# A change to a kernel

A Trainium2 kernel in raw Bass. Each change is traced through the code before it is run; then its result is given, and at the end why.

## The inputs

From the reference program:

~~~python
D_MODEL = 1024
BATCH = 1
SEQ = 512
DEPTH = 1
DEC_BATCH = 8
DEC_SEQ = 1
PAST_LEN = 4096
PAGE_SIZE = 128
DH = 64
HA = 8
KVA = 2
GA = HA // KVA
IDX_H = 4
IDX_D = 64
IDX_TOPK = 256
HB = 8
KVB = 2
GB = HB // KVB
CMP_LEN = 32
CMP_STRIDE = 16
CMP_HID = 64
SLC_LEN = 64
SLC_N = 16
WINDOW = 512
MEM_TOK = 256
HM = 4
DHM = 128
N_BUCKETS = 32
MAX_DIST = 128
N_KEYS = 128
N_EXPERTS = N_KEYS * N_KEYS
PEER_HEADS = 8
PEER_DK = 128
PEER_TOPK = 16
MIX_W = 512
N_BRANCH = 3
Q_BLOCK = 128
SLC_Q_BLOCK = 32
PEER_BLOCK = 128
EPS = 1e-6
IN_SPLITS = (('q_a', HA * DH), ('kv_a', KVA * 2 * DH), ('q_idx', IDX_H * IDX_D), ('w_idx', IDX_H), ('k_idx', IDX_D), ('q_b', HB * DH), ('kv_cmp', KVB * 2 * DH), ('kv_slc', KVB * 2 * DH), ('kv_win', KVB * 2 * DH), ('g_nsa', HB * 3), ('q_m', HM * DHM))
IN_W = sum(n for _, n in IN_SPLITS)
kernel_name = 'hybrid_dsa_nsa_mem_peer_step'
~~~

The reference program's inputs, by name, type and shape:

~~~text
x_prompt: float32 [1, 512, 1024]
x_sample: float32 [8, 1, 1024]
mem_prompt: float32 [1, 256, 1024]
cache_a_kv: float32 [320, 128, 2, 2, 64]
cache_a_kidx: float32 [320, 128, 64]
cache_cmp_kv: float32 [320, 128, 2, 2, 64]
cache_slc_kv: float32 [320, 128, 2, 2, 64]
cache_win_kv: float32 [8, 512, 2, 2, 64]
cache_mem_kv: float32 [8, 256, 4, 2, 128]
page_table: int32 [8, 32]
ln_mix: float32 [1024]
w_in: float32 [1024, 2908]
g_qa: float32 [64]
g_ka: float32 [64]
g_qb: float32 [64]
g_kcmp: float32 [64]
g_kslc: float32 [64]
g_kwin: float32 [64]
g_qm: float32 [128]
g_km: float32 [128]
rel_table: float32 [32, 16]
w_cmp1: float32 [2, 32, 64, 64]
w_cmp2: float32 [2, 64, 64]
cmp_pe: float32 [2, 32, 64]
ln_mem: float32 [1024]
w_mem_kv: float32 [1024, 1024]
w_gate: float32 [1024, 3072]
w_branch: float32 [3, 512, 1024]
w_out: float32 [1024, 1024]
ln_ffn: float32 [1024]
w_pq: float32 [1024, 1024]
sub_keys: float32 [2, 128, 64]
u_tab: float32 [16384, 1024]
v_tab: float32 [16384, 1024]
~~~

## The kernel

This version passes the check below. Parts that the changes do not touch are left out, as marked.

~~~python
import math
from contextlib import ExitStack, contextmanager
import numpy as np
import concourse.bass as bass
from concourse import mybir
F32 = mybir.dt.float32
U32 = mybir.dt.uint32
I32 = mybir.dt.int32
ALU = mybir.AluOpType
ACT = mybir.ActivationFunctionType
AX = mybir.AxisListType.X
P = 128
D = 1024
KD = D // P
NPOOL = 320
SEQ, DB, PAST, PAGE = 512, 8, 4096, 128
NPAGE = PAST // PAGE
TP = SEQ // P
NT = TP + 1
ROWS = [P] * TP + [DB]
NCOL = SEQ + DB
DH, HQ, KV, GRP = 64, 8, 2, 4
IH, TOPA_P, TOPA_S = 4, 128, 256
STRIDE, HID = 16, 64
NCH_S, NCH_P = PAST // STRIDE, SEQ // STRIDE
NCMP_S, NCMP_P = NCH_S - 1, NCH_P - 1
OCT = 8
BLK, NBLK, NSEL = 64, PAST // 64, 16
WIN, MEM, HM, DHM = 512, 256, 4, 128
NB = 32
HP, NKEY, PTOP = 8, 128, 16
# ... lines 32 to 34 left out
Q_A, KV_A, Q_I, W_I, K_I = 0, 512, 768, 1024, 1028
Q_B, KV_C, KV_S, KV_W, G_N, Q_M, IN_W = 1092, 1604, 1860, 2116, 2372, 2396, 2908
# ... lines 37 to 46 left out
class Chain:
# ... lines 48 to 51 left out
        ins.then_inc(self.sem, 1)
        return self.n
    def need(self, count):
        self.eng.wait_ge(self.sem, count)
# ... lines 56 to 62 stand in the diff
LAST_MERGE, LAST_TURN, LAST_LINEAR, LAST_NORM, LAST_ROWS = 10, 3, 10, 6, 30
GATHERED, MIXED = 8, 25
SAMPLE_ROWS = 485
LANDING, BEHIND = 5, 3
# ... lines 67 to 73 stand in the diff
        return n >= HP * PTOP
    if m == SETTLE + 2:
        return False
    indexing = LAST_AT + RETRIEVE_LAST
    if NEXT_AT <= step < indexing or step < RETRIEVE_HALF and m % 2 or step < NEXT_AT and m % 4 == 0:
# ... lines 79 to 81 left out
def v_counts():
    by_dve = [adds_on_vector(n) for n in range(TP * HP * PTOP)]
# ... lines 84 to 113 left out
class Beside:
    def __init__(self, ended):
        self.ended, self.stages, self.before = ended, {name: [] for name in ENGINES}, 0
# ... lines 117 to 119 left out
    def stage(self, first, last, give_back, counted=True):
# ... lines 121 to 123 left out
    def advance(self, name, eng, step):
        while True:
            if self.now[name] is None:
# ... lines 127 to 132 left out
            work, at, first, last, counted = self.now[name]
            if first + at * (last - first) > step:
                return
            at = next(work, None)
            if at is None:
# ... lines 138 to 145 left out
class SideStage:
    def __init__(self, beside, first, last, give_back, counted):
        self.beside, self.first, self.last, self.taken = beside, first, last, 0
# ... lines 149 to 167 left out
    def __exit__(self, *error):
        clears, work = self.clears, self.sync_program
        if clears or work:
            def program(sp):
                for sem in clears:
                    sp.sem_clear(sem)
                yield from (work(sp) or ()) if work else ()
# ... lines 175 to 177 left out
class Kernel:
# ... lines 179 to 181 left out
        self.ctx = ExitStack()
        self.live = []
    def sem(self, name):
        live = self.live if self.beside is None else self.beside.live
# ... lines 186 to 193 left out
    def block(self, steps=1, apart=False):
        if self.beside is None:
# ... lines 196 to 235 left out
    def retire(self, sems):
        self.live = [s for s in self.live if all(s is not other for other in sems)]
        if self.aside is not None:
            self.aside.live = [s for s in self.aside.live if all(s is not other for other in sems)]
        self.beside.reuse(sems)
    def recycle(self):
        if self.beside is not None:
# ... lines 243 to 250 left out
    def ps(self, name, shape, ctx, dt=F32):
# ... lines 252 to 284 left out
    def norm_rows(self, tag, load, gain, rows, out_t, keep=None, space=None, steps=NORM):
        nc, ident = self.nc, self.ident
        nt = len(rows)
        ctx = ExitStack()
# ... lines 289 to 359 left out
    def linear(self, tag, xt, rows, weights, width, out, add=None, also=(), loaded=None, space=None, step=512, steps=LINEAR, ahead=()):
# ... lines 361 to 363 left out
        ctx = ExitStack()
        with ctx:
# ... lines 366 to 368 left out
            w_in = [self.sem(f"{tag}_w_in{b}") for b in range(2)] if loaded is None else loaded[1]
# ... lines 370 to 424 left out
    def norm_heads(self, tag, x, rows, groups, space=None, steps=1, after=None):
        nc = self.nc
        heads = sum(g[1] for g in groups)
        ctx = ExitStack()
        with ctx:
            nt = len(rows)
            sq, ss = space or (self.sb(f"{tag}_sq", [P, 512], F32, ctx), self.sb(f"{tag}_ss", [P, nt, heads], F32, ctx))
            chain, sums_done, root_done = (self.sem(f"{tag}_{n}") for n in ("chain", "sums", "root"))
# ... lines 433 to 470 left out
        ctx = ExitStack()
# ... lines 472 to 523 left out
    def build(self):
        nc, i, o = self.nc, self.i, self.o
        with self.ctx:
# ... lines 527 to 529 left out
            xT = self.sb("xn_t", [P, KD, NCOL])
# ... lines 531 to 533 left out
            o_all = self.o_all = self.sb("branch_rows_t", [P, 12 * SEQ])
# ... lines 535 to 543 left out
    def attention(self, ctx):
# ... lines 545 to 556 left out
        self.kc_t = self.sb("cmp_k_t", [P, DB, NCH_S], F32, ctx)
# ... lines 558 to 566 left out
        work = ExitStack()
# ... lines 568 to 580 left out
    def prepare(self, ctx):
        i = self.i
        lane = {name: Beside(self.sem(f"{name}_ended")) for name in ("tables", "rows", "first")}
        tables, rows, first = self.lanes = lane["tables"], lane["rows"], lane["first"]
# ... lines 585 to 592 left out
        with banks:
            banks.enter_context(self.nc.psum_tensor("bank_pad", [P, 4, 512], F32))
            self.beside = first
            with ExitStack():
                self.mixed_in = self.norm_rows("mix", self.xs, i["ln_mix"], ROWS, self.xT, steps=12,
                                               space=(rows_of(0), rows_of(NT * D), late[:, :D], late[:, D:2 * D], small[:, 8:]))
# ... lines 599 to 615 left out
        first.next_step = 45
# ... lines 617 to 623 left out
    def project(self, ctx, first):
        pr = self.pr = self.sb("proj", [P, NT, IN_W], F32, ctx)
        self.project_heads(pr)
    def store_and_turn(self):
        i, o, pr = self.i, self.o, self.pr
# ... lines 629 to 636 left out
    def project_heads(self, pr):
# ... lines 638 to 648 left out
        sq, first, sums = words[:, :512], 512, []
        for _, _, groups in chunks:
# ... lines 651 to 653 left out
        ctx = ExitStack()
        with ctx:
# ... lines 656 to 658 left out
            mm_done, even_out, odd_out, chain, sums_done, root_done = (self.sem(f"in_{n}") for n in ("mm", "even_out", "odd_out", "chain", "sums", "root"))
# ... lines 660 to 677 left out
            with self.block(62) as block:
# ... lines 679 to 701 left out
                def _(act):
                    def root(j):
                        act.wait_ge(sums_done, j + 1)
                        act.activation(sums[j], sums[j], ACT.Sqrt).then_inc(root_done, 1)
# ... lines 706 to 762 left out
    def keep_rows(self, pairs):
        pr, vals, w_idx, g_nsa = self.pr, self.vals, self.w_idx, self.g_nsa
# ... lines 765 to 767 left out
        ctx = ExitStack()
        with ctx:
# ... lines 770 to 782 left out
            with self.block(4, apart=True) as block:
                @block.gpsimd
                def _(pool):
                    pool.wait_ge(self.lanes[2].ended, self.compressed)
                    for t, r in enumerate(ROWS):
# ... lines 788 to 790 left out
                        pool.tensor_copy(w_idx[:r, t, :], pr[:r, t, W_I:W_I + IH]).then_inc(kept, 1)
                @block.scalar
                def _(act):
                    for t, r in enumerate(ROWS):
                        act.activation(g_nsa[:r, t, :], pr[:r, t, G_N:G_N + 3 * HQ], ACT.Sigmoid).then_inc(gated, 1)
# ... lines 796 to 807 left out
    def memory_rows(self, ss):
# ... lines 809 to 812 left out
        def space(first, shape):
# ... lines 814 to 816 left out
        first = KD * MEM + 2 * mt * D
        w = words[:, first:first + 2 * KD * 256].rearrange("p (b k n) -> p b k n", b=2, n=256)
        self.norm_rows("mem", [i["mem_prompt"][0, P * t:P * t + P, :] for t in range(mt)], i["ln_mem"], [P] * mt, mem_t,
                       space=(x, xn, early[:, :D], early[:, D:2 * D], ss[:, :mt]), steps=6)
        self.linear("mem_kv", mem_t, [P] * mt, i["w_mem_kv"], HM * 2 * DHM, mkv, space=w, step=256, steps=12)
        self.norm_heads("mem_heads", mkv, [P] * mt, [(0, HM, 2 * DHM, DHM, self.g128[:, 1, :])],
                        space=(early[:, :512], early[:, D:D + mt * HM].rearrange("p (t h) -> p t h", h=HM)), steps=4)
# ... lines 824 to 843 left out
        ctx = ExitStack()
# ... lines 845 to 939 left out
    def turn_heads(self, store):
        pr, ht, ident, less = self.pr, self.ht, self.ident, self.less
        batches = []
        for t, r in enumerate(ROWS):
            row = pr[:r, t, :]
            if t < TP:
                keys = [row[:, c0 + 128 * g:c0 + 128 * g + DH] for c0 in (KV_A, KV_S, KV_W) for g in range(KV)] + [row[:, K_I:K_I + DH]]
# ... lines 947 to 1002 left out
    def compress_prompt(self, turned, ps):
        ident, pr = self.ident, self.pr
# ... lines 1005 to 1020 left out
        chain, ct_mm, ct_done, hid_mm, hid_done, out_mm, kn_done, root_done, sq_sum, kt_mm = (self.sem(f"cp_{x}") for x in (
            "chain", "ct_mm", "ct", "hid_mm", "hid", "out_mm", "kn", "root", "sq_sum", "kt_mm"))
# ... lines 1023 to 1111 left out
    def compress_samples(self, tmp, wts, weights, part):
# ... lines 1113 to 1116 left out
        NBUF, HALF = 3, NCH_S // 2
        PAIRS = STRIDE // 2
        if True:
# ... lines 1120 to 1137 left out
            with self.block(COMPRESS) as block:
# ... lines 1139 to 1162 left out
                def _(pe):
# ... lines 1164 to 1185 left out
                    def second(u):
# ... lines 1187 to 1244 left out
                def _(dve):
# ... lines 1246 to 1263 left out
                    def keys(u):
# ... lines 1265 to 1293 left out
        ctx = ExitStack()
# ... lines 1295 to 1299 left out
    def bias_of(self, head, first, count, step=1):
        last = SEQ - 1 - first
        return self.bias_t[:, head, last - step * (count - 1):last + 1:step][:, ::-1]
    def select_prompt(self):
        nc, ht, w_idx, mask = self.nc, self.ht, self.w_idx, self.mask_a
        ctx = ExitStack()
        with ctx:
            pos = self.sb("ix_relu", [P, 4, SEQ], F32, ctx)
            work = mask
# ... lines 1309 to 1312 left out
            with nc.Block() as block:
                @block.sync
                def _(sp):
                    for n in (2, 3, 0, 1):
                        sp.dma_start(self.bias_t[:, 4 * n:4 * n + 4, :], bass.AP(self.s["bias_back"].tensor, 1 + 640 * 4 * n, [[1, P], [640, 4], [1, SEQ]])).then_inc(bias_in, 16)
# ... lines 1318 to 1354 left out
    def search(self, dve, chain, best):
# ... lines 1356 to 1374 left out
    def attend_prompt(self):
        nc, ht, ident = self.nc, self.ht, self.ident
        ctx = ExitStack()
# ... lines 1378 to 1385 left out
        def keys(u):
            kind, h, t = units[u]
            return {"c": min(NCMP_P, (P // STRIDE) * t + 7), "m": MEM}.get(kind, P * (t + 1))
        def parts(u):
            return [(k, min(P, keys(u) - P * k)) for k in range(-(-keys(u) // P))]
        with ctx:
# ... lines 1392 to 1404 left out
            N = n // 2
# ... lines 1406 to 1413 left out
            with nc.Block() as block:
# ... lines 1415 to 1520 left out
                def _(dve):
# ... lines 1522 to 1563 left out
                    search = self.search(dve, search_chain, best)
# ... lines 1565 to 1579 left out
    def sample_attention(self):
        words = self.side_space()
        wts = words[:, :2 * (STRIDE // 2) * P].rearrange("p (c r n) -> p c r n", c=2, n=P)
        part = words[:, 2 * (STRIDE // 2) * P:2 * (STRIDE // 2) * P + 2 * 2 * KV * NCH_S].rearrange("p (u c g n) -> p u c g n", u=2, c=2, g=KV)
        main = self.beside
        picked = ExitStack()
        with picked:
# ... lines 1587 to 1590 left out
            with tmp:
# ... lines 1592 to 1598 left out
                with ExitStack() as sk:
                    chosen = self.select_keys(sk, [(main.ended, indexed)])
# ... lines 1601 to 1613 left out
        self.part = self.sb("partition_no", [P, 1], I32, ctx)
        self.row_of = self.sb("chunk_rows", [P, 2 * DB], U32, ctx)
    def fill_constants(self):
        nc, i = self.nc, self.i
        own, group, heads = self.own_mask, self.group_of, self.heads_of
# ... lines 1619 to 1625 left out
        loaded, made, chain = self.sem("sc_loaded"), self.sem("sc_made"), self.sem("sc_chain")
# ... lines 1627 to 1667 left out
        done, chain = self.sem("qz_done"), self.sem("qz_chain")
# ... lines 1669 to 1684 left out
    def attend_samples(self, tag, nk, q0, qz, keys, values, acc, turned=True, waits=(), bias_t=None, bias=None, own=None, own_bias=0,
# ... lines 1686 to 1688 left out
        BH = DB * HQ
# ... lines 1690 to 1694 left out
        with tmp:
# ... lines 1696 to 1698 left out
            pr = self.sb(f"{tag}_p", [BH, nk + DB], F32, ctx)
# ... lines 1700 to 1724 left out
            with self.block(steps) as block:
                @block.tensor
                def _(pe):
                    def turn(u):
# ... lines 1729 to 1733 left out
                        pe.transpose(kt_ps[:, u % 2, :m], keys(b, j), ident[:m, :m]).then_inc(k_turned, 1)
# ... lines 1735 to 1761 left out
                    else:
                        for b in range(DB):
                            yield max(1.5 / steps, scoring * b / DB)
                            pe.matmul(l_ps[:, 0, :nk], qz[:, b, :], keys(b), start=(b == 0), stop=(b == DB - 1)).then_inc(scored, 1)
# ... lines 1766 to 1791 left out
                def _(act):
# ... lines 1793 to 1801 left out
                    act.activation(pr[:, :nk + nown], pr[:, :nk + nown], ACT.Exp, bias=mx[:], accum_out=sm[:]).then_inc(exp_done, 1)
                @block.vector
                def _(dve):
# ... lines 1805 to 1835 left out
                    dve.tensor_scalar(pr[:, :nk + nown], pr[:, :nk + nown], sm[:, 0:1], None, ALU.mult).then_inc(prob_done, 1)
# ... lines 1837 to 1854 left out
                    if out0 is not None:
                        for g in range(KV):
                            half, h0 = slice(DH * g, DH * g + DH), GRP * g + (1 - g)
# ... lines 1858 to 1860 left out
                        for g in range(KV):
                            half, h0 = slice(DH * g, DH * g + DH), GRP * g + g
# ... lines 1863 to 1870 left out
        outer, ctx = ExitStack(), ExitStack()
# ... lines 1872 to 1882 left out
    def sample_dsa(self, ctx, sl_rows, sl_bias, sl_bias_rows, qz, nsa, bank, phys, past_ix, is_new, placed):
# ... lines 1884 to 1900 left out
            self.attend_samples("cm_at", NCMP_S, HQ, qz, keys=lambda b: self.kc_t[:, b, :NCMP_S],
                                values=lambda b, j: self.vc[:min(P, NCMP_S - P * j), b, j].rearrange("p g d -> p (g d)"), acc=nsa, turned=False,
                                waits=lambda b: [queries], bias=self.bias_cmp, prob=prob, gate=self.gate_bh[:, 0:1], add=False, steps=CMP_AT, scoring=0.3)
# ... lines 1904 to 1908 left out
            chain, was_new, old_self, new_self = (self.sem(f"da_{n}") for n in ("chain", "was_new", "old_self", "new_self"))
# ... lines 1910 to 1955 left out
        ctx = ExitStack()
# ... lines 1957 to 2048 left out
    def select_keys(self, ctx, ready):
# ... lines 2050 to 2052 left out
        W = PAST // NSEG
        LOWEST = -3e38
        with banks:
            work = self.sb("sk_work", [P, W + 1], F32, ctx)
# ... lines 2057 to 2091 left out
            with self.block(SELECT) as block:
                @block.scalar
                def _(act):
                    for sem, value in ready:
                        act.wait_ge(sem, value)
                    act.dma_start(work[:, :W], bass.AP(s["score"].tensor, 0, [[W, NSEG], [PAST, DB], [1, W]])).then_inc(work_in, 16)
                    with nc.allow_non_contiguous_dma(reason="one score of each sample"):
                        act.wait_ge(padded, 1)
                        act.dma_start(work[P - DB:P, W:W + 1], self.new_score[:]).then_inc(work_in, 16)
# ... lines 2101 to 2132 left out
                def _(dve):
# ... lines 2134 to 2136 left out
                    dve.memset(work[:, W:W + 1], LOWEST).then_inc(padded, 1)
# ... lines 2138 to 2239 left out
    def sample_slc(self, rows, bias, bias_in, qz, nsa, windowed):
        i = self.i
        ctx = ExitStack()
        NG = DB * KV
        with ctx:
# ... lines 2245 to 2259 left out
            self.attend_samples("sl_at", NSEL * BLK, HQ, qz, keys=lambda b, j: kv[b][:, 0, j], values=lambda b, j: kv[b][:, 1, j], acc=nsa, waits=lambda b: [(kv_in[b], 16 * KV)],
                                bias=bias.rearrange("p (q i) -> p i q", i=OCT), own=1, own_bias=1, own_mask=self.own_mask, gate=self.gate_bh[:, 1:2],
                                add=True, behind=[windowed], out0=4, steps=SEL_AT, scoring=0.65)
    def compressed_space(self):
        return self.kc_t[:].rearrange("p b n -> p (b n)"), self.vc[:].rearrange("p b j g d -> p (b j g d)")
    def pick_blocks(self, prob, rows, bias_rows):
        BH, NG = DB * HQ, DB * KV
        ctx = ExitStack()
        with ctx:
            pad = self.sb("pb_pad", [BH, NCH_S + 1], F32, ctx)
            imp = self.sb("pb_imp", [BH, 2, NBLK], F32, ctx)
            work = self.sb("pb_work", [NG, NBLK], F32, ctx)
            best = self.sb("pb_best", [NG, 2, 8], F32, ctx)
            blk = self.sb("pb_blk", [NG, NSEL], U32, ctx)
            parts = self.sb("pb_parts", [NG, 2, NSEL], U32, ctx)
# ... lines 2275 to 2288 left out
            with self.block(8) as block:
# ... lines 2290 to 2304 left out
                def _(dve):
# ... lines 2306 to 2327 left out
                    c.link(dve.max_index(blk[:, 8:16], best[:, 1], work[:]))
# ... lines 2329 to 2333 left out
                    c.link(dve.tensor_scalar(parts[:, 0], blk[:], 1, None, ALU.logical_shift_right))
                    c.link(dve.tensor_scalar(parts[:, 1], blk[:], 1, None, ALU.bitwise_and))
                    c.link(dve.tensor_copy(pf[:], parts[:]))
# ... lines 2337 to 2349 left out
    def side_space(self):
        return self.xT[:].rearrange("p a b -> p (a b)")
    def sample_window(self, ctx, qz, nsa, queries, compressed, compared):
# ... lines 2353 to 2366 left out
        self.attend_samples("wi_at", WIN, HQ, qz, keys=lambda b: kt[:, b, :], values=lambda b, j: v[:, b, j].rearrange("p g d -> p (g d)"), acc=nsa,
                            turned=False, waits=lambda b: [queries, (rows_in, 32)], bias=self.bias_win, own=2, own_bias=1, own_mask=self.own_mask,
                            gate=self.gate_bh[:, 2:3], add=True, behind=compared, ctx=ctx, banks=banks[:], steps=WIN_AT, scoring=0.3)
        self.beside = lane
        return self.aside.ended, self.aside.before
    def sample_memory(self, ps, queries):
# ... lines 2373 to 2377 left out
        pr = words[:BH, BH * BH:BH * BH + MEM]
# ... lines 2379 to 2385 left out
        used, q_done, chain, soft_in, exp_done, prob_done, p_turned, p_out = (self.sem(f"me_{n}") for n in (
            "used", "q", "chain", "soft_in", "exp", "prob", "p_turned", "p_out"))
        def at(n):
            return 0.1 + 0.4 * n / DB if n < DB else 0.6 + 0.35 * (n - DB) / DB
        with self.block(MEMORY) as block:
# ... lines 2391 to 2400 left out
            def _(pe):
# ... lines 2402 to 2412 left out
                for j in range(mt):
                    last = pe.transpose(pt_ps[:, BH * j:BH * j + BH], pr[:, P * j:P * j + P], ident[:BH, :BH])
# ... lines 2415 to 2427 left out
            def _(act):
                yield 0.52
                act.wait_ge(soft_in, 1)
                act.activation(pr, l_ps, ACT.Exp, bias=mx, scale=DHM ** -0.5, accum_out=sm).then_inc(exp_done, 1)
            @block.vector
            def _(dve):
# ... lines 2434 to 2444 left out
                dve.tensor_scalar(pr, pr, sm, None, ALU.mult).then_inc(prob_done, 1)
# ... lines 2446 to 2452 left out
    def finish_samples(self, load_x, h, xf):
        tag, rows, x_t, o_t, i = "fs", [DB], self.x8_t, self.o8_t, self.i
        t_view = o_t[:, :KD]
        tmp = ExitStack()
        with tmp:
# ... lines 2458 to 2474 left out
            space = h, xf, words[:, :D], words[:, D:2 * D], self.sb(f"{tag}_ffn_ss", [P, 1], F32, tmp)
            self.norm_rows(f"{tag}_ffn", h, i["ln_ffn"], rows, t_view, keep=xf, space=space, steps=LAST_NORM)
# ... lines 2477 to 2484 left out
    def prompt_experts(self, h):
        ctx = ExitStack()
        with ctx:
            idx = self.e_idx = self.sb("e_idx", [P, TP, HP * PTOP], U32, ctx)
            gate = self.e_gate = self.sb("e_gate", [P, TP, HP * PTOP], F32, ctx)
            dots = self.sb("ex_dots", [P, TP, HP * PTOP], F32, ctx)
            coef = self.sb("ex_coef", [P, TP, HP * PTOP], F32, ctx)
# ... lines 2492 to 2496 left out
            keys = self.sb("pk_sk_t", [P, NKEY], F32, ctx)
            o_pairs = self.o_all[:].rearrange("p (a b) -> p a b", b=2 * D)
            fixed = [new_pairs[:, 0], new_pairs[:, 1], old_pairs[:, 0], old_pairs[:, 1]]
            sums = self.sb("pk_first_sum", [P, HP], F32, ctx)
            search = self.vals[:].rearrange("p a b c d -> p (a b c d)")
# ... lines 2502 to 2505 left out
            with moving:
                spare = self.sb("ex_early_pair", [P, 2, 2 * D], F32, moving)
                early = list(self.compressed_space()) + [spare[:, 0]]
                late = ExitStack()
                with late:
                    wg = [self.sb(f"fq_wg{n}", [P, KD, 512], F32, late)[:] for n in range(2)]
                    wb = self.sb("fq_wb", [P, 2, 4, 512], F32, late)
                    late_in = self.sem("fq_late_in")
                    work = ExitStack()
# ... lines 2515 to 2534 stand in the diff
                    self.aside.next_step = NEXT_AT
                    self.retrieve(second, [(0, (0, HP // 2))], RETRIEVE_NEXT)
                    self.beside = beside
                self.retire(loaded[0] + loaded[1])
                self.recycle()
# ... lines 2540 to 2548 stand in the diff
            self.sample_attention()
            work = ExitStack()
            with work:
                self.finish(work, keys)
            self.live += beside.live + beside.to_clear + self.aside.live
            self.beside = None
            self.mix_prompt(idx, gate, dots, coef, pair=pair, x=lambda t: self.xf_prompt[:, t], y=lambda t: y[:, t % 2], diag=diag, y_ps=y_ps,
                            chosen=chosen, beside=beside, aside=self.aside, merged=merged)
    def finish(self, ctx, keys):
# ... lines 2558 to 2561 left out
        self.expert_samples(h[:, 0], xf[:DB, 0, :], keys, self.iota32[:, :PTOP])
    def merge(self, tag, xT, oT, rows, mixed, also, weights, after=(), early=(), g_ps=None, sig=None, gate8=None, jobs=None, begun=0, late_in=None, settled=None):
        nc, i = self.nc, self.i
        nt, depth = len(rows), len(weights[0])
        ctx = ExitStack()
        samples = gate8 is not None
# ... lines 2568 to 2575 left out
        with ctx:
            wg, wb = weights
            ps8 = self.ps(f"{tag}_mg_ps8", [DB, 512], ctx) if samples else None
            g_ps = g_ps if g_ps is not None else self.ps(f"{tag}_mg_g_ps", [P, 2, 512], ctx)
# ... lines 2580 to 2585 left out
            with self.block(MERGE) as block:
# ... lines 2587 to 2619 left out
                def _(pe):
                    for u, (j, t) in enumerate(units):
# ... lines 2622 to 2639 left out
                        for k in range(KD):
                            last = pe.matmul(g_ps[:r, u % 2, :], xT[:, k, cols], wg[j % depth][:, k, :], start=(k == 0), stop=(k == KD - 1))
# ... lines 2642 to 2679 left out
    def merge_samples(self, tag, oT, mixed, also, wb, after):
        i = self.i
        ctx = ExitStack()
        jobs = [(q, c) for q in range(2) for c in range(3)]
        J = len(jobs)
        with ctx:
# ... lines 2686 to 2690 left out
            with self.block(LAST_MERGE) as block:
# ... lines 2692 to 2717 left out
                def _(dve):
                    ch = Chain(dve, chain)
                    for j, (q, c) in enumerate(jobs):
# ... lines 2721 to 2723 left out
                            dve.wait_ge(gate_in, 16)
                        dve.wait_ge(branch_mm, j + 1)
                        if c == 0:
                            ch.link(dve.tensor_tensor(m, gate8[:, j, :], u_ps[:, j, :], ALU.mult))
# ... lines 2728 to 2734 stand in the diff
        keys_t, iota_f = keys, self.iota32[:, :PTOP]
        if space:
            score_parts, words, ss = space
            v, ix, ixf = (words[:, HK * PTOP * n:HK * PTOP * (n + 1)].rearrange("p (h k) -> p h k", k=PTOP) for n in range(3))
            at = 3 * HK * PTOP
            fv, fp = (words[:, at + HP * PTOP * n:at + HP * PTOP * (n + 1)].rearrange("p (h k) -> p h k", k=PTOP) for n in range(2))
            at += 2 * HP * PTOP
# ... lines 2742 to 2744 left out
        else:
            sc = self.sb(f"{tag}_pk_score", [P, HK, NKEY], F32, ctx)[:]
# ... lines 2747 to 2749 left out
            cand = self.sb(f"{tag}_pk_cand", [P, HP, PTOP, PTOP], F32, ctx)[:]
            fv = self.sb(f"{tag}_pk_fv", [P, HP, PTOP], F32, ctx)
            fp = self.sb(f"{tag}_pk_fp", [P, HP, PTOP], U32, ctx)
            fa = self.sb(f"{tag}_pk_fa", [P, 2, HP, PTOP], U32, ctx)
            faf = self.sb(f"{tag}_pk_faf", [P, 2, HP, PTOP], F32, ctx)
            hot = self.sb(f"{tag}_pk_hot", [P, HP, PTOP, PTOP], F32, ctx)[:]
            sel = self.sb(f"{tag}_pk_sel", [P, 2, HP, PTOP], F32, ctx)
            ss = self.sb(f"{tag}_pk_sum", [P, HP], F32, ctx)
        parts = range(len(score_parts) if space else 2)
        def group(n, a):
# ... lines 2760 to 2766 stand in the diff
            "mm", "out", "taken", "tile", "chain", "diff", "exp"))
        c = Chain(None, chain)
        def scores(pe, n):
            t, r = n, rows[n]
            for a in parts:
# ... lines 2772 to 2775 left out
                for b in range(4):
                    for p in range(2):
                        half = slice(DH * p, DH * p + DH)
                        last = pe.matmul(s_ps[:r, 2 * a + p, b, :], q_t[half, 4 * a + b, P * t:P * t + r], keys_t[half, :],
# ... lines 2780 to 2782 left out
        def keep(act, n):
# ... lines 2784 to 2786 left out
            for a in parts:
                for p in range(2):
                    if group(n, a) < 0:
                        continue
# ... lines 2791 to 2797 stand in the diff
            act.activation(fv[:r, h], fv[:r, h], ACT.Exp).then_inc(exp_done, 1)
        def pick(dve, n, heads=(0, HP)):
            t, r = n, rows[n]
            c.eng = dve
            (h0, h1), m = heads, heads[1] - heads[0]
            h, hk = slice(h0, h1), slice(2 * h0, 2 * h1)
            scores_of = score_rows(h0, h1)
            cand_of, hot_of = (scores_of.rearrange("p k n -> p (k n)").rearrange("p (h a b) -> p h a b", a=PTOP, b=PTOP),) * 2 if space else (cand[:, h], hot[:, h])
# ... lines 2806 to 2827 left out
            dve.wait_ge(out_done, 2 * group(n, 0 if h1 <= HP // 2 else 1) + 2)
            yield from top16(2 * m, lambda k: scores_of[:r, k, :], v[:, hk], ix[:, hk])
            if h1 == HP:
# ... lines 2831 to 2853 left out
            cols = slice(PTOP * h0, PTOP * h1)
            first, second = (sel[:, a] for a in range(2))
            c.link(dve.scalar_tensor_tensor(out=flat(first), in0=flat(first), scalar=float(NKEY), in1=flat(second), op0=ALU.mult, op1=ALU.add))
            dve.tensor_copy(e_idx[:r, t0 + t, cols], flat(first)).then_inc(idx_done, 1)
# ... lines 2858 to 2860 left out
        def gate(dve, n, heads=(0, HP)):
            t, r = n, rows[n]
            h, m, done = slice(*heads), heads[1] - heads[0], turn_of(n, heads) + 1
            c.eng = dve
            dve.wait_ge(exp_done, done)
            c.link(dve.tensor_reduce(ss[:r, h], fv[:r, h], AX, ALU.add))
            c.link(dve.reciprocal(ss[:r, h], ss[:r, h]))
            dve.tensor_tensor(e_gate[:r, t0 + t, PTOP * heads[0]:PTOP * heads[1]].rearrange("p (h k) -> p h k", h=m), fv[:r, h],
# ... lines 2869 to 2875 stand in the diff
        xT, xf, t_view = self.xT, self.xf_prompt[:, 0], self.o_first[:, :KD]
        early, late = self.compressed_space()
        mixed = early[:, :D].rearrange("p (t n) -> p t n", t=1)
        junk, gb = late[:, :D], late[:, D:]
        held = len(self.live)
        ctx = ExitStack()
        with ctx:
# ... lines 2883 to 2891 left out
            q0, c0 = LATE_JOBS[0]
            q1, c1 = LATE_JOBS[1]
            self.merge("fp", xT[:, :, :P], self.o_first, [P], mixed, [(h[:, 0, :], self.xs[0])], weights=ring, g_ps=acc,
                       sig=junk.rearrange("p (a n) -> p a n", a=2),
                       early=[(gb, i["ln_ffn"].partition_broadcast(P), gain_in), (keys[:], i["sub_keys"], keys_in),
# ... lines 2897 to 2900 left out
            turns = [(mixed[:, 0], t_view), (xf, t_view), (mixed[:, 0], xT)]
            def ahead(n):
                return self.xf_prompt[:, n + 1, 512 * q0:512 * q0 + 512]
            with nc.Block() as block:
# ... lines 2905 to 2909 left out
                def _(pe):
# ... lines 2911 to 2940 left out
                    part["scores"](pe, 0)
                    for n in range(AHEAD):
                        cols = slice(P * (n + 1), P * (n + 2))
                        for k in range(KD):
                            last = pe.matmul(acc[:, n, :], xT[:, k, cols], wg[0][:, k, :], start=(k == 0), stop=(k == KD - 1))
# ... lines 2946 to 2951 left out
                def _(act):
# ... lines 2953 to 2962 left out
                    act.wait_ge(mm, 3)
                    act.copy(mixed[:, 0, :512], acc[:, 0, :]).then_inc(acc_out[0], 1)
                    out(2)
                    part["keep"](act, 0)
# ... lines 2967 to 2973 stand in the diff
                    def out(n):
                        dve.wait_ge(turned, 2 * n + 2)
                        dve.tensor_copy(turns[n][1][:, 4:8, :P], tr[:, 1]).then_inc(half_out[1], 1)
                    out(0)
# ... lines 2978 to 2986 left out
                    dve.wait_ge(mm, 4)
                    dve.tensor_copy(mixed[:, 0, 512:], acc[:, 1, :]).then_inc(acc_out[1], 1)
                    out(2)
                    def merge_ahead(n):
# ... lines 2991 to 3002 stand in the diff
    def merge_late(self, wg, wb, side, late_in, used):
        halves = side.rearrange("p (t n) -> p t n", n=D)
        out_in, pq_in = ([self.gather_sem(f"fq_{n}_in{b}") for b in range(2)] for n in ("out", "pq"))
        self.merge("fq", self.xT[:, :, P:SEQ], self.o_rest, [P] * (TP - 1), self.xf_prompt[:, 1:], [], weights=(wg, [wb[:, 1], wb[:, 0]]),
                   sig=halves[:, 0].rearrange("p (a n) -> p a n", a=2), gate8=halves[:DB, 1, :512], jobs=LATE_JOBS, begun=AHEAD, late_in=late_in,
# ... lines 3008 to 3012 left out
    def finish_late(self, part, wg, wb, side, y1, gb, loaded):
        nc, i, ident = self.nc, self.i, self.ident
        nt = TP - 1
        xT, xf, t_view = self.xT[:, :, P:SEQ], self.xf_prompt[:, 1:], self.o_rest[:, :KD]
        words = wg[1].rearrange("p k n -> p (k n)")
        queries = words[:, :nt * D].rearrange("p (t n) -> p t n", n=D)
        halves = side.rearrange("p (t n) -> p t n", n=D)
        h = [y1, halves[:, 0], halves[:, 1]]
# ... lines 3021 to 3023 left out
        ctx = ExitStack()
        with ctx:
# ... lines 3026 to 3035 left out
            def target(n, a):
                dst, t = (t_view, M.index(n)) if n in M else (t_view, X.index(n)) if n in X else (xT, Q.index(n))
                return dst[:, 4 * a:4 * a + 4, P * t:P * t + P]
            with self.block(LATE) as block:
# ... lines 3040 to 3056 left out
                def _(pe):
# ... lines 3058 to 3103 left out
                    part["scores"](pe, 0)
# ... lines 3105 to 3113 left out
                def _(act):
# ... lines 3115 to 3146 left out
                    part["keep"](act, 0)
# ... lines 3148 to 3214 left out
    def retrieve(self, part, pieces, steps, settled=None):
        size = [(heads[1] - heads[0]) / HP for _, heads in pieces]
        total = sum(size)
        begin = [sum(size[:k]) / total for k in range(len(pieces) + 1)]
        tiles = range(len(pieces)) if part["scored_beside"] else ()
        def ahead(k, share):
            return begin[k - 1] + share * (begin[k] - begin[k - 1]) if k else 0.0
        with self.block(steps) as block:
            if settled:
                @block.sync
                def _(sp):
                    yield 1.0
                    sp.wait_ge(*settled)
            if tiles:
                @block.tensor
                def _(pe):
                    for k in tiles:
                        yield ahead(k, 0.3)
                        part["scores"](pe, pieces[k][0])
            @block.scalar
            def _(act):
                for k, (n, heads) in enumerate(pieces):
                    if k in tiles:
                        yield ahead(k, 0.65)
                        part["keep"](act, n)
                    if k:
                        yield begin[k]
                        part["soft"](act, *pieces[k - 1])
                yield 1.0
                part["soft"](act, *pieces[-1])
            @block.vector
            def _(dve):
                for k, (n, heads) in enumerate(pieces):
                    moves = 9 * (heads[1] - heads[0]) * 2 - 4
                    for m, _ in enumerate(part["pick"](dve, n, heads)):
                        yield begin[k] + min(m / moves, 1.0) * (begin[k + 1] - begin[k])
                    yield begin[k + 1]
                    part["gate"](dve, n, heads)
    def mix_prompt(self, idx, gate, dots, coef, pair, x, y, diag, y_ps, chosen, beside, aside, merged):
        nc, i, ident, o = self.nc, self.i, self.ident, self.o
        SLOTS = HP * PTOP
        NS = TP * SLOTS
        pair_in, h_in, (dot_done, gelu_done, coef_done, diag_done, mix_done, acc_done, y_done) = self.mix_sems
        stored = [self.stores("y_even"), self.stores("y_odd")]
        by_dve, dve_upto, pe_upto = v_counts()
        pe_slots = [n for n in range(NS) if not by_dve[n]]
# ... lines 3261 to 3266 stand in the diff
            return pair(n)[:, :D]
        def v(n):
            return pair(n)[:, D:]
        with nc.Block() as block:
            @block.gpsimd
            def _(pool):
                for s in range(end):
                    beside.advance("gpsimd", pool, s - BEHIND)
# ... lines 3275 to 3282 stand in the diff
                            pool.wait_ge(dot_done, s - NBUF + 1)
                            if by_dve[s - NBUF]:
                                pool.wait_ge(acc_done, dve_upto[s - NBUF])
                            else:
# ... lines 3287 to 3292 left out
            def _(dve):
                def finish(t):
                    dve.wait_ge(mix_done, pe_upto[SLOTS * (t + 1) - 1])
                    dve.wait_ge(acc_done, dve_upto[SLOTS * (t + 1) - 1])
# ... lines 3297 to 3301 left out
                for s in range(end):
# ... lines 3303 to 3321 left out
                    if n >= 0 and n % SLOTS == SLOTS - 1:
                        finish(n // SLOTS)
# ... lines 3324 to 3326 left out
            def _(act):
# ... lines 3328 to 3331 left out
                for s in range(end):
# ... lines 3333 to 3335 left out
                    if 0 <= n < NS:
# ... lines 3337 to 3341 left out
                        act.activation(c, c, ACT.Copy, scale=gate[:, t, m:m + 1]).then_inc(coef_done, 1)
# ... lines 3343 to 3348 left out
                    if n >= 0 and n % SLOTS == SLOTS - 1:
                        t = n // SLOTS
# ... lines 3351 to 3353 left out
                    if n >= 0 and n % SLOTS == SLOTS - 1 and n // SLOTS + 2 < TP:
                        load(n // SLOTS + 2)
# ... lines 3356 to 3382 left out
    def expert_samples(self, y, xf, keys_t, iota_f):
        nc, i, ident = self.nc, self.i, self.ident
        N, HALF, AT = PTOP // 2, P // 2, P + DB
        ctx = ExitStack()
        with ctx:
            q = self.sb("es_q", [P, (HP + 1) * P], F32, ctx)
            sc = self.sb("es_score", [P, 2, NKEY], F32, ctx)
# ... lines 3390 to 3401 left out
            gate = self.sb("es_gate", [P, N], F32, ctx)
# ... lines 3403 to 3407 left out
            pairs = [own[:, n] for n in range(N - 4)] + [free[:, 2 * D * n:2 * D * n + 2 * D] for n in range(2)] + list(self.compressed_space())
# ... lines 3409 to 3415 left out
            (zeroed, q_done, same_done, scored, score_out, spread, x_out, chain, idx_done, top_done, exp_done, gate_done, dot_done, gelu_done, coef_done, diag_done,
             mix_done, y_done) = (self.sem(f"es_{n}") for n in (
                 "zeroed", "q", "same", "scored", "score_out", "spread", "x_out", "chain", "idx", "top", "exp", "gate", "dot", "gelu", "coef", "diag",
# ... lines 3419 to 3421 left out
            with self.block(LAST_ROWS) as block:
                @block.gpsimd
                def _(pool):
                    pool.memset(q[:], 0.0).then_inc(zeroed, 1)
                    for n in range(N):
                        yield at(GATHERED + 0.8 * n)
                        if n == 0:
                            pool.wait_ge(idx_done, 2)
# ... lines 3430 to 3432 left out
                def _(pe):
                    yield at(1)
                    pe.wait_ge(q_done, 2)
                    for p in range(2):
                        half = slice(DH * p, DH * p + DH)
                        for k in range(HP):
                            last = pe.matmul(s_ps[:, p, :NKEY], q[half, P * k:P * k + P], keys_t[half, :], start=(k == 0), stop=(k == HP - 1))
# ... lines 3440 to 3453 left out
                def _(act):
                    yield at(1.5)
                    act.wait_ge(scored, 1)
                    act.copy(sc[:], s_ps[:, :, :NKEY]).then_inc(score_out, 1)
# ... lines 3458 to 3464 left out
                    for n in range(N):
# ... lines 3466 to 3472 left out
                        act.activation(one, one, ACT.Copy, scale=gate[:, n:n + 1]).then_inc(coef_done, 1)
# ... lines 3474 to 3481 left out
                def _(dve):
# ... lines 3483 to 3525 left out
                    halves = [(slice(HALF * n, HALF * n + HALF), slice(N * n, N * n + N)) for n in range(2)]
                    for rows, cols in halves:
                        dve.tensor_copy(idx[rows, :], sel[rows, 0, cols]).then_inc(idx_done, 1)
# ... lines 3529 to 3532 left out
                    for rows, cols in halves:
                        dve.tensor_scalar(gate[rows, :], fv[rows, cols], total[rows, 0:1], None, ALU.mult).then_inc(gate_done, 1)
# ... lines 3535 to 3560 left out
def kernel(**inputs):
# ... lines 3562 to 3570 left out
    for name in _INS:
# ... lines 3572 to 3590 left out
        if name == "cache_mem_kv":
            a = a.reshape(DB, MEM // P, P, HM, 2, DHM)
            keys = _np.ascontiguousarray(a[..., 0, :].transpose(4, 0, 3, 1, 2)).reshape(DHM, DB * HM * MEM)
# ... lines 3594 to 3620 left out
~~~

## The check

Each version is built for the chip and then run in the instruction-level simulator with its race detector on. The run must end, and the outputs must be finite and agree with the reference within bounds. A version can fail by a data race, a semaphore race, a deadlock, NaN or inf, wrong values, a read of memory that it has not written, or a refusal by the build. The simulator fills memory that was never written with NaN and refuses most reads of bytes that still belong to an earlier tile.

## Change 1, to the kernel above

~~~diff
--- before.py
+++ after.py
@@ -56,7 +56,7 @@
     def link(self, ins):
         self.need(self.put(ins))
 FIRST_TILES = 1
-RETRIEVE_HALF, MERGE, LATE, NEXT_AT, RETRIEVE_NEXT, LAST_AT, RETRIEVE_LAST = 22, 62, 36, 88, 24, 112, 96
+RETRIEVE_HALF, MERGE, LATE, NEXT_AT, RETRIEVE_NEXT, LAST_AT, RETRIEVE_LAST = 30, 62, 36, 88, 24, 112, 96
 TURN, LINEAR, NORM = 4, 16, 9
 INDEX, COMPRESS, SELECT, PICKED = 28, 103, 44, 14
 WIN_AT, MEMORY, CMP_AT, DSA_ROWS, DSA_AT, SEL_ROWS, SEL_AT = 16, 60, 14, 26, 18, 12, 40
@@ -67,7 +67,8 @@
 ROW_MOVES = 140
 NBUF, NDIAG = 7, 4
 LAG, SETTLE, RELOAD = 3, 4, 60
-LATE_JOBS, AHEAD = [(1, 1), (1, 0), (1, 2), (0, 0), (0, 1), (0, 2)], 2
+LATE_JOBS, AHEAD = [(1, 1), (1, 0), (1, 2), (0, 0), (0, 1), (0, 2)], 1
+FIRST_HEADS = HP // 4
 def adds_on_vector(n):
     step, m = n + LAG, n % (HP * PTOP)
     if m < SETTLE + 2:
@@ -2515,20 +2516,21 @@
                     with work:
                         chosen = self.sem("pk_idx")
                         parts = [self.compressed_space()[0][:, D:], y[:, 1]]
-                        first = self.retrieval("pk", self.xT, [P], work, keys, chosen, halves=True, space=(parts, search, sums))
+                        pieces = [(0, heads) for heads in ((0, FIRST_HEADS), (FIRST_HEADS, HP // 2), (HP // 2, HP))]
+                        first = self.retrieval("pk", self.xT, [P], work, keys, chosen, pieces, space=(parts, search, sums))
                         self.finish_first(h, first, keys, y_ps, old_pairs, wg, wb, spare, late_in)
                     self.mix_sems = ([self.sem(f"ex_pair_in{n}") for n in range(NBUF)], [self.sem(f"ex_h_in{n}") for n in range(2)],
                                      [self.sem(f"ex_{n}") for n in ("dot", "gelu", "coef", "diag", "mix", "acc", "y")])
                     beside, self.aside = Beside(self.sem("beside_ended")), Beside(self.sem("aside_ended"))
                     self.beside = self.aside
-                    self.retrieve(first, [(0, (HP // 2, HP))], RETRIEVE_HALF)
+                    self.retrieve(first, pieces[1:], RETRIEVE_HALF)
                     self.beside = beside
                     loaded = self.merge_late(wg, wb, spare[:, 1], late_in, first["sems"])
                     self.beside = self.aside
                     work = ExitStack()
                     with work:
                         part = self.o_rest[:, KD:].rearrange("p a b -> p (a b)")[:, :D]
-                        second = self.retrieval("p1", self.xT[:, :, P:2 * P], [P], work, keys, chosen, 1, halves=True, space=([part], search, sums))
+                        second = self.retrieval("p1", self.xT[:, :, P:2 * P], [P], work, keys, chosen, [(0, (0, HP // 2))], 1, space=([part], search, sums))
                         self.beside = beside
                         self.finish_late(second, wg, wb, spare[:, 1], y[:, 1], part, loaded)
                     self.beside = self.aside
@@ -2540,9 +2542,10 @@
                 merged = beside.before
                 work = ExitStack()
                 with work:
-                    rest = self.retrieval("pr", self.xT[:, :, P:SEQ], [P] * (TP - 1), work, keys, chosen, 1, skipped=1)
+                    pieces = [(0, (HP // 2, HP))] + [(n, (0, HP)) for n in range(1, TP - 1)]
+                    rest = self.retrieval("pr", self.xT[:, :, P:SEQ], [P] * (TP - 1), work, keys, chosen, pieces, 1, skipped=1)
                     beside.next_step = LAST_AT
-                    self.retrieve(rest, [(0, (HP // 2, HP))] + [(n, (0, HP)) for n in range(1, TP - 1)], RETRIEVE_LAST,
+                    self.retrieve(rest, pieces, RETRIEVE_LAST,
                                   (self.aside.ended, self.aside.before))
             self.retire(second["sems"])
             self.recycle()
@@ -2728,7 +2731,7 @@
                         else:
                             ch.link(dve.tensor_tensor(gate8[:, j, :], gate8[:, j, :], u_ps[:, j, :], ALU.mult))
                             ch.link(dve.tensor_tensor(m, m, gate8[:, j, :], ALU.add))
-    def retrieval(self, tag, q_t, rows, ctx, keys, idx_done, t0=0, halves=False, space=None, skipped=0):
+    def retrieval(self, tag, q_t, rows, ctx, keys, idx_done, order, t0=0, space=None, skipped=0):
         nc, i, ident = self.nc, self.i, self.ident
         HK = 2 * HP
         e_idx, e_gate = self.e_idx, self.e_gate
@@ -2760,7 +2763,8 @@
             return 2 * n + a - skipped
         def score_rows(h0, h1):
             if space:
-                return score_parts[h0 // (HP // 2)].rearrange("p (k n) -> p k n", n=NKEY)
+                first = h0 % (HP // 2)
+                return score_parts[h0 // (HP // 2)].rearrange("p (k n) -> p k n", n=NKEY)[:, 2 * first:2 * (first + h1 - h0)]
             return sc[:, 2 * h0:2 * h1]
         s_ps = self.ps(f"{tag}_pk_s_ps", [P, 2 * len(parts), 4, NKEY], ctx)
         mm, out_done, taken, tile_done, chain, diff_done, exp_done = (self.sem(f"{tag}_{n}") for n in (
@@ -2791,7 +2795,7 @@
                     act.wait_ge(mm, 2 * group(n, a) + p + 1)
                     act.copy(score_rows(4 * a, 4 * a + 4)[:r, p::2, :], s_ps[:r, 2 * a + p]).then_inc(out_done, 1)
         def turn_of(n, heads):
-            return n + (1 if halves and (n or heads[0]) else 0)
+            return order.index((n, heads))
         def soft(act, n, heads=(0, HP)):
             r, h = rows[n], slice(*heads)
             act.wait_ge(diff_done, turn_of(n, heads) + 1)
@@ -2869,7 +2873,7 @@
                               ss[:r, h].unsqueeze(2).to_broadcast([r, m, PTOP]), ALU.mult).then_inc(tile_done, 1)
             dve.wait_ge(tile_done, done)
         return {"tag": tag, "rows": rows, "scores": scores, "keep": keep, "soft": soft, "pick": pick, "gate": gate, "idx_done": idx_done,
-                "chain": c, "keys_t": keys_t, "halves": halves, "scored_beside": space is None,
+                "chain": c, "keys_t": keys_t, "scored_beside": space is None,
                 "sems": [mm, out_done, taken, tile_done, chain, diff_done, exp_done]}
     def finish_first(self, h, part, keys, acc, free, wg, wb, spare, late_in):
         nc, i, ident = self.nc, self.i, self.ident
@@ -2967,7 +2971,7 @@
                     for n in range(AHEAD):
                         act.wait_ge(gated, n + 1)
                         act.activation(ahead(n), acc[:, n, :], ACT.Sigmoid).then_inc(gate_out, 1)
-                    part["soft"](act, 0, (0, HP // 2))
+                    part["soft"](act, 0, (0, FIRST_HEADS))
                 @block.vector
                 def _(dve):
                     c = Chain(dve, chain)
@@ -2991,12 +2995,10 @@
                         dve.wait_ge(gate_out, n + 1)
                         dve.wait_ge(branched, n + 1)
                         c.link(dve.tensor_tensor(ahead(n), ahead(n), tr[:, n].rearrange("p k r -> p (k r)"), ALU.mult))
-                    for m, _ in enumerate(part["pick"](dve, 0, (0, HP // 2))):
-                        if m == 40:
+                    for m, _ in enumerate(part["pick"](dve, 0, (0, FIRST_HEADS))):
+                        if m == 32:
                             merge_ahead(0)
-                        if m == 64:
-                            merge_ahead(1)
-                    part["gate"](dve, 0, (0, HP // 2))
+                    part["gate"](dve, 0, (0, FIRST_HEADS))
         used, self.live = self.live[held:], self.live[:held]
         nc.clear_and_free_semaphores(used)
         nc.all_engine_barrier()
@@ -3261,6 +3263,7 @@
         first_pe = {next(n for n in pe_slots if n // SLOTS == t) for t in range(TP)}
         last_pe = {max(n for n in pe_slots if n // SLOTS == t) for t in range(TP)}
         end = NS + LAG + 1 + SETTLE
+        starts = [0, FIRST_HEADS * PTOP, SLOTS // 2, SLOTS, 3 * SLOTS // 2, 2 * SLOTS, 3 * SLOTS]
         def at(n):
             return n // SLOTS, n % SLOTS
         def u(n):
@@ -3275,8 +3278,8 @@
                     aside.advance("gpsimd", pool, s - BEHIND)
                     if s < NS:
                         t, m = at(s)
-                        if m == 0 or m == SLOTS // 2 and t < 2:
-                            pool.wait_ge(chosen, (2 * t if t < 2 else t + 2) + (2 if m else 1))
+                        if s in starts:
+                            pool.wait_ge(chosen, starts.index(s) + 1)
                         if s == ROW_MOVES:
                             pool.wait_ge(beside.ended, merged)
                         if s >= NBUF:
~~~

### Trace

1. The diff, hunk by hunk.
 - `RETRIEVE_HALF` goes from 22 to 30, the step span of one side stage.
 - `AHEAD` goes from 2 to 1 (trips over `acc`, `tr`, `xf_prompt` in `finish_first`, and `begun` in `merge_late`). `FIRST_HEADS = 2` is new.
 - The first tile is cut into three pieces, heads (0,2), (2,4) and (4,8). The last two go to `self.retrieve(first, pieces[1:], RETRIEVE_HALF)`, and `second` gets a one-entry order.
 - `rest` gets its piece list as the order.
 - `retrieval` takes `order` in place of `halves`.
 - `score_rows` slices inside a score part.
 - `turn_of` becomes `order.index((n, heads))`, which sets the `diff_done`, `exp_done` and `tile_done` values.
 - The returned dict loses `"halves"`.
 - In `finish_first`, `soft`, `pick` and `gate` run on heads (0,2), and `merge_ahead(0)` fires at m == 32.
 - `mix_prompt` gates gathers by the list `starts` on `chosen`.

2. `turn_of`. For `first`, (0,(0,2)) gives 0, (0,(2,4)) gives 1 and (0,(4,8)) gives 2, so `soft` waits `diff_done` for 1, 2, 3 in the order in which `pick` runs. For `second`, `order` is [(0,(0,4))] and the call uses (0,(0,4)), giving 0. For `rest`, the pieces (0,(4,8)), (1,(0,8)), (2,(0,8)) give 0, 1, 2, as the old n + 0 gave. All the tuples are plain ints, so `index` finds them. The counts hold.

3. `starts` against `chosen`. `SLOTS` is 128, so `starts` is [0, 32, 64, 128, 192, 256, 384]. `idx_done` rises once per piece: three for tile 0, then `second` (tile 1, heads 0 to 3, slots 128 to 191), then `rest` (192 to 255, then 256 and 384). At s = 32 the wait is 2, at 64 it is 3, at 192 it is 5, at 384 it is 7. Each gather group has its indices before it starts.

4. `score_rows`. A part holds D = 1024 words, which is 8 rows of 128. (0,2) gives rows 0:4 of part 0, (2,4) gives rows 4:8 of part 0, and (4,8) gives `first = 0` and rows 0:8 of part 1. `keep` calls (4a, 4a+4), which is rows 0:8. The view `"p (h a b)"` needs 256 words a head, and 4 rows of 128 make 2 heads, so the shapes agree. Candidates of (0,2) overwrite rows 0:4 only, so rows 4:8 survive for the next piece. Inside the part the pieces are disjoint.

5. `pick` waits `out_done` for 2 * group(0,0) + 2 = 2 with h1 = 2 or 4, and for 4 with h1 = 8. `keep` supplies two per part. This closes.

6. m == 32: does `pick` yield that often for two heads? `moves = 9 * 2 * 2 - 4 = 32`, and `min(m / moves, 1.0)` clamps, which only has a purpose if m can pass `moves`. Most of the yields are in left-out lines, so this is not settled. If m stops at 31, `merge_ahead(0)` is lost and tile 1's first gate is never multiplied.

7. `AHEAD = 1`. PE runs `acc[:, 0, :]` only, ACT waits `gated` for 1, and DVE waits `gate_out` and `branched` for 1. The loops shown scale together. How `merge` consumes `begun=1` is left out, as are any uses of the key `"halves"`.

8. Lifetime of part 0. `parts = [self.compressed_space()[0][:, D:], y[:, 1]]`, so part 0 is words 1024 to 2047 of each partition of `kc_t` (DB * NCH_S = 2048 words). Before the change, heads 0 to 3 were picked inside `finish_first`, which ends with `nc.all_engine_barrier()`, so part 0 was dead when `mix_prompt` began. Only part 1, in `y[:, 1]`, was read beside the mix. Now heads 2 and 3 are picked in `self.retrieve(first, pieces[1:], ...)`, a stage of `self.aside`, which `mix_prompt` advances. Their scores are rows 4:8 of part 0, words 1536 to 2047 of `kc_t`, read and overwritten with candidates during the mix. Who else has those bytes then?

9. `early = list(self.compressed_space()) + [spare[:, 0]]`, with `spare` named `ex_early_pair`, and `fixed` holds four pairs. Four plus three is `NBUF = 7`, so the gather ring of the early slots has `kc_t`, a full 2 * D words, as one slot. The body of `pair` is left out, but seven buffers cannot be formed early from the printed lists without all three `early` entries.

10. The Pool loop by hand. At s = 0, `pool.wait_ge(chosen, 1)` passes, since heads (0,2) were finished before the barrier. For s = 1 to 6, `s in starts` is false, `s == ROW_MOVES` (140) is false, and `if s >= NBUF` skips the slot wait. All seven slots are therefore filled with no wait on anything in the retrieve stage; the next `chosen` wait is at s = 32. One of these gathers lands on all 2048 words of `kc_t`.

11. The DVE side. Piece (2,4) is 2 of 6 heads, so it spans the first third of 30 steps, about steps 0 to 10. Its top-16 reads of rows 4:8, its candidate writes and the second search all lie there. DVE's dependence on Pool runs through pair arrivals; nothing printed makes Pool wait for DVE before s = 32. `aside.advance("gpsimd", ...)` carries only the stage's own programs, and `retrieve` has no gpsimd program. Here no wait or barrier orders the DMA after piece (2,4) on DVE. The gather's write and the pick's accesses to words 1536 to 2047 are unordered.

12. Could a wait hide in lines 3287 to 3292? They follow the printed `s >= NBUF` branch, where slots are reused; the first seven trips show their conditions. A protection there would have had no purpose in the earlier version, where part 0 was already dead.

13. Weighing. Pieces, turns and `chosen` counts close. The m == 32 count is open and would give wrong values. The part 0 scores of heads 2 and 3, left live in an early gather slot, meet the gathers within the first seven steps on any schedule, and the race detector should report that before any value is compared. The forecast is a data race on `kc_t` between a pair gather and the vector search.

Verdict before the run: it fails with a data race (chance of passing: 12 in 100).

### Result

The version failed with a data race.

~~~text
RaceCondition: Single-core race (core 0)
WRITE(cmp_k_t) without proper synchronization with prior op READ(cmp_k_t) which is DVE instruction #953, but this WRITE is only synchronized with DVE instructions through #952. The current op is SDMA packets on SWDGE queue 0 (qPoolDynamic) engines 0,1,2,3,4,5,6,7,8,9,10,11,12,13,14,15 (#4 on engine 0).
Prior Instruction I-9108 : DVE Max wait:S[pk_out]>=2 out=[dt.float32@values_set+64:[[1920, 128], [1, 8]]] in=[dt.float32@cmp_k_t_set+1536:[[2048, 128], [1, 128]]]  update:S[pk_chain]++1
Current Instruction I-6189 :  PL DMACopy out=[dt.float32@cmp_k_t_set:[[2048, 128], [1, 2048]]] in=[dt.float32@in_uv_tab_set:[[2048, 16384], [1, 2048]], dt.uint32@e_idx_set+4:[[512, 128], [1, 1]], R[Pool_last_index_6187]] queue=qPoolDynamic mode=Copy oob_is_err=True cce_op=AluOpType.bypass single_packet=False ant_dge_precooked=False  update:S[ex_pair_in4]+=16
~~~

## Trying a fix

Steps 8 to 11 found it: gather #4 (`ex_pair_in4`) writes all 2048 words of `cmp_k_t`, while `DVE Max` #953 reads 128 at +1536, a head 2 score row. Waiting would likely stall DVE on that pair; `spare[:, 1, D:]` avoids the ring, with `gate8` limited to `:512`.

~~~diff
--- before.py
+++ after.py
@@ -2516,5 +2516,5 @@
                     with work:
                         chosen = self.sem("pk_idx")
-                        parts = [self.compressed_space()[0][:, D:], y[:, 1]]
+                        parts = [spare[:, 1, D:], y[:, 1]]
                         pieces = [(0, heads) for heads in ((0, FIRST_HEADS), (FIRST_HEADS, HP // 2), (HP // 2, HP))]
                         first = self.retrieval("pk", self.xT, [P], work, keys, chosen, pieces, space=(parts, search, sums))
~~~

Rows 0:4 are dead at the barrier; rows 4:8 then occupy `halves[:, 1, 512:]`, clear of `sig`, `gate8` and the gathered `spare[:, 0]`, until `finish_late` takes that half. No size or count changes. The risks are left-out uses of `spare` in `finish_first`, an unprinted use of the same half in `merge_late`, and m == 32 never being reached, which the race may have hidden. The printed slices favour a pass, moderately. Chance of passing: 66 in 100.

The patched version passed the check.

The pass confirms that nothing else touches words 512 to 1023 of `spare[:, 1, D:]` unordered in this run; the patched version was not run on a chip. It cures the fault: the live score rows leave the gathered buffer, with no wait added, and all three pieces stay. That the left-out lines of `finish_first` and `merge_late` leave `spare[:, 1, D:]` free while its score rows are live was a guess, which the pass bears out. No other printed place shows the slip.

## Why change 1 failed

A DMA engine waits for no semaphore itself: as the Trainium skill's page "DMA: Bandwidth & Descriptors" says, any wait happens on the issuing sequencer before dispatch. A gather into a reused buffer must therefore be issued after a wait or a barrier that covers the buffer's last use by another engine. In the passing kernel `nc.all_engine_barrier()` gave that order, since part 0 was dead before the mix. A chip could overwrite live scores and choose wrong experts (not run).

The trace in hindsight. The forecast was right. Steps 8 to 10 decided it: part 0 live past the barrier, and `kc_t` a gather slot filled without a wait on the moved piece.

Step 11 is false in "nothing printed makes Pool wait for DVE before s = 32". At s = 0 `pool.wait_ge(chosen, 1)` waits for the increment of `dve.tensor_copy`, and `dot_done` is waited for from s = 7. What holds is that the wait at s = 0 covers heads (0,2) alone, and that trips 1 to 6 have no printed wait.

Step 9 inferred the slot from the count 4 + 3 = 7, because `pair` is left out; the message confirms it. Step 12 rested on left-out lines, and the message bears it out. Step 6's doubt about m == 32 is kept unchanged by the patched version, whose pass makes it likely that the yield is reached.

To carry over. When a change moves part of a computation from before a barrier to a stage beside later work, list every buffer it still reads or writes and check each against what that later work accesses without being ordered against the moved part, such as the first `NBUF` gathers here.
